# Giving the opening normalise-and-transpose pipeline its own staging buffers in a gated conv/pool hybrid layer kernel

A Trainium2 kernel in raw Bass for eight cores, reviewed for correctness before it was run.

## The reference

~~~python
import jax, jax.numpy as jnp
from jax import lax
import numpy as np
D_MODEL = 1024
BATCH = 8
SEQ = 2048
DEPTH = 1
DEC_BATCH = 128
DEC_SEQ = 8
PAST_LEN = 16384
PAGE_SIZE = 128
D_CONV = D_MODEL
CONV_WIDTH = 3
POOL_WINDOWS = (2, 4, 8, 16)
N_POOL_GROUPS = len(POOL_WINDOWS)
D_POOL = D_MODEL
POOL_GROUP = D_POOL // N_POOL_GROUPS
POOL_BUF = max(POOL_WINDOWS) - 1
D_FF = 4 * D_MODEL
D_IN_ALL = 3 * D_CONV + D_POOL + 2 * D_MODEL
EPS = 1e-6
kernel_name = "gated_conv_pool_hybrid_step"
def rmsnorm(x, g):
    xf = x.astype(jnp.float32)
    r = lax.rsqrt(jnp.mean(xf * xf, axis=-1, keepdims=True) + EPS)
    return (xf * r * g.astype(jnp.float32)).astype(x.dtype)
def short_gated_conv(xv, b, c, buf, w_conv):
    T = xv.shape[1]
    z = c * xv
    zc = jnp.concatenate([buf.astype(z.dtype), z], axis=1)
    y = zc[:, 0:T] * w_conv[0]
    for k in range(1, CONV_WIDTH):
        y = y + zc[:, k:k + T] * w_conv[k]
    return b * y, zc[:, -(CONV_WIDTH - 1):]
def multiscale_pool(u, buf, start_pos, w_pool_group, pool_scale):
    Bsz, T, _ = u.shape
    uc = jnp.concatenate([buf.astype(u.dtype), u], axis=1)
    cs = jnp.cumsum(uc.astype(jnp.float32), axis=1)
    cs = jnp.concatenate([jnp.zeros((Bsz, 1, D_POOL), jnp.float32), cs], axis=1)
    pos = start_pos + jnp.arange(T, dtype=jnp.int32)
    uf = u.astype(jnp.float32)
    off = POOL_BUF + 1
    groups = []
    for gi, w in enumerate(POOL_WINDOWS):
        sl = slice(gi * POOL_GROUP, (gi + 1) * POOL_GROUP)
        win_sum = cs[:, off:off + T, sl] - cs[:, off - w:off - w + T, sl]
        count = jnp.minimum(w, pos + 1).astype(jnp.float32)[None, :, None]
        groups.append(win_sum / count - uf[:, :, sl])
    pooled = jnp.stack(groups, axis=2)
    y = jnp.einsum('btgi,gio->btgo', pooled, w_pool_group.astype(jnp.float32))
    y = y.reshape(Bsz, T, D_POOL) * pool_scale.astype(jnp.float32)
    return y.astype(u.dtype), uc[:, -POOL_BUF:]
def layer(x, conv_buf, pool_buf, start_pos, g_pre_mix, w_in, b_gate, w_conv, w_out_conv,
          w_pool_group, pool_scale, w_o, g_post_mix, g_pre_mlp, w_up, w_down, g_post_mlp):
    h = rmsnorm(x, g_pre_mix)
    p = h @ w_in
    o = 0
    xv = p[..., o:o + D_CONV]; o += D_CONV
    bg = p[..., o:o + D_CONV]; o += D_CONV
    cg = p[..., o:o + D_CONV]; o += D_CONV
    u = p[..., o:o + D_POOL]; o += D_POOL
    gate_pre = p[..., o:o + 2 * D_MODEL]
    ya, conv_new = short_gated_conv(xv, bg, cg, conv_buf, w_conv)
    ya = ya @ w_out_conv
    yb, pool_new = multiscale_pool(u, pool_buf, start_pos, w_pool_group, pool_scale)
    gates = jax.nn.sigmoid((gate_pre + b_gate).astype(jnp.float32)).astype(x.dtype)
    merged = gates[..., :D_MODEL] * ya + gates[..., D_MODEL:] * yb
    x = x + rmsnorm(merged @ w_o, g_post_mix)
    h2 = rmsnorm(x, g_pre_mlp)
    f = jnp.square(jax.nn.relu(h2 @ w_up)) @ w_down
    x = x + rmsnorm(f, g_post_mlp)
    return x, conv_new, pool_new
def setup_inputs(seed: int = 0) -> dict:
    key = jax.random.key(seed)
    ks = jax.random.split(key, 16)
    n = jax.random.normal
    f32 = jnp.float32
    return {
        "x_prompt": n(ks[0], (BATCH, SEQ, D_MODEL), f32),
        "x_sample": n(ks[1], (DEC_BATCH, DEC_SEQ, D_MODEL), f32),
        "state_conv": n(ks[2], (DEPTH, DEC_BATCH, CONV_WIDTH - 1, D_CONV), f32),
        "state_pool": n(ks[3], (DEPTH, DEC_BATCH, POOL_BUF, D_POOL), f32),
        "g_pre_mix": 1.0 + 0.05 * n(ks[4], (DEPTH, D_MODEL), f32),
        "w_in": n(ks[5], (DEPTH, D_MODEL, D_IN_ALL), f32) * D_MODEL ** -0.5,
        "b_gate": 0.1 * n(ks[6], (DEPTH, 2 * D_MODEL), f32),
        "w_conv": n(ks[7], (DEPTH, CONV_WIDTH, D_CONV), f32) * CONV_WIDTH ** -0.5,
        "w_out_conv": n(ks[8], (DEPTH, D_CONV, D_MODEL), f32) * D_CONV ** -0.5,
        "w_pool_group": n(ks[9], (DEPTH, N_POOL_GROUPS, POOL_GROUP, POOL_GROUP), f32) * POOL_GROUP ** -0.5,
        "pool_scale": 1.0 + 0.05 * n(ks[10], (DEPTH, D_POOL), f32),
        "w_o": n(ks[11], (DEPTH, D_MODEL, D_MODEL), f32) * D_MODEL ** -0.5,
        "g_post_mix": 1.0 + 0.05 * n(ks[12], (DEPTH, D_MODEL), f32),
        "g_pre_mlp": 1.0 + 0.05 * n(ks[13], (DEPTH, D_MODEL), f32),
        "w_up": n(ks[14], (DEPTH, D_MODEL, D_FF), f32) * D_MODEL ** -0.5,
        "w_down": n(ks[15], (DEPTH, D_FF, D_MODEL), f32) * D_FF ** -0.5,
        "g_post_mlp": 1.0 + 0.05 * n(jax.random.fold_in(key, 99), (DEPTH, D_MODEL), f32),
    }
def reference(x_prompt, x_sample, state_conv, state_pool, g_pre_mix, w_in, b_gate, w_conv,
              w_out_conv, w_pool_group, pool_scale, w_o, g_post_mix, g_pre_mlp, w_up, w_down,
              g_post_mlp):
    yp, ys = x_prompt, x_sample
    nb_p = x_prompt.shape[0]
    conv_p, pool_p, conv_s, pool_s = [], [], [], []
    for l in range(DEPTH):
        params = (g_pre_mix[l], w_in[l], b_gate[l], w_conv[l], w_out_conv[l], w_pool_group[l],
                  pool_scale[l], w_o[l], g_post_mix[l], g_pre_mlp[l], w_up[l], w_down[l],
                  g_post_mlp[l])
        zero_conv = jnp.zeros((nb_p, CONV_WIDTH - 1, D_CONV), x_prompt.dtype)
        zero_pool = jnp.zeros((nb_p, POOL_BUF, D_POOL), x_prompt.dtype)
        yp, cp, pp = layer(yp, zero_conv, zero_pool, 0, *params)
        ys, cs_, ps = layer(ys, state_conv[l], state_pool[l], PAST_LEN, *params)
        conv_p.append(cp); pool_p.append(pp); conv_s.append(cs_); pool_s.append(ps)
    new_conv_prompt = jnp.stack(conv_p, axis=0)
    new_pool_prompt = jnp.stack(pool_p, axis=0)
    new_conv_sample = jnp.stack(conv_s, axis=0)
    new_pool_sample = jnp.stack(pool_s, axis=0)
    return (yp, ys, new_conv_prompt, new_pool_prompt, new_conv_sample, new_pool_sample)
~~~

## The kernel before

This version produced NaN or inf:

~~~text
NonfiniteError: PS has 223 nan elements, 0.170135498046875%
~~~

~~~python
import numpy as np
from contextlib import ExitStack
import concourse.bass as bass
import concourse.mybir as mybir
from concourse.bass_utils import run_bass_kernel_spmd
F32 = mybir.dt.float32
BF16 = mybir.dt.bfloat16
ALU = mybir.AluOpType
AF = mybir.ActivationFunctionType
SZ = {F32: 4, BF16: 2}
D = 1024
KC = 8
DFF = 4096
EPS = 1e-6
NCORES = 8
POOL_W = (2, 4, 8, 16)
def _prod(xs):
    r = 1
    for x in xs:
        r *= int(x)
    return r
class _Op:
    __slots__ = ("eng", "fn", "deps", "signal", "pos", "dma", "name", "sig", "wait_val")
    def __init__(self, eng, fn, name):
        self.eng = eng
        self.fn = fn
        self.deps = set()
        self.signal = True
        self.pos = None
        self.dma = None
        self.name = name
        self.sig = None
        self.wait_val = None
class Prog:
    ENG = ("pe", "act", "dve", "pool", "sp")
    def __init__(self, nc):
        self.nc = nc
        self.engs = {"pe": nc.tensor, "act": nc.scalar, "dve": nc.vector,
                     "pool": nc.gpsimd, "sp": nc.sync}
        self.streams = {e: [] for e in self.ENG}
        self.recs = {}
        self.dma_cnt = {}
        self.out_dmas = []
    @staticmethod
    def _iv(ap):
        t = ap.tensor
        if type(t).__name__.startswith("DRam"):
            return None
        esz = SZ[ap.dtype]
        pbytes = _prod(t.shape[1:]) * SZ[t.dtype]
        off = int(ap.offset) * esz
        lo = off % pbytes
        dims = list(ap.ap)
        p0 = off // pbytes
        p1 = p0 + ((int(dims[0][1]) - 1) * abs(int(dims[0][0])) * esz) // pbytes + 1
        fd = sorted([(abs(int(st)) * esz, int(cnt)) for (st, cnt) in dims[1:] if int(cnt) > 1], key=lambda d: -d[0])
        def rec(base, ds):
            if not ds:
                return [(base, base + esz)]
            inner = esz + sum((c - 1) * s_ for s_, c in ds[1:])
            s0, c0 = ds[0]
            if s0 >= 2 * inner and c0 <= 32:
                out = []
                for i in range(c0):
                    out += rec(base + i * s0, ds[1:])
                return out
            return [(base, base + esz + sum((c - 1) * s_ for s_, c in ds))]
        ivs = rec(lo, fd)
        if len(ivs) > 64:
            ivs = [(lo, lo + esz + sum((c - 1) * s_ for s_, c in fd))]
        return t.name, ivs, p0, p1
    def _acc(self, op, ap, is_write):
        iv = self._iv(ap)
        if iv is None:
            return
        key, ivs, p0, p1 = iv
        for (lo, hi) in ivs:
            self._acc1(op, key, lo, hi, p0, p1, is_write)
    def _acc1(self, op, key, lo, hi, p0, p1, is_write):
        recs = self.recs.get(key, [])
        new = []
        for r in recs:
            rlo, rhi, rop, rw, rp0, rp1 = r
            if rhi <= lo or rlo >= hi or rp1 <= p0 or rp0 >= p1:
                new.append(r)
                continue
            if (is_write or rw) and rop is not op:
                op.deps.add(rop)
            cov = rlo >= lo and rhi <= hi and rp0 >= p0 and rp1 <= p1
            if is_write and cov:
                continue
            if (not is_write) and (not rw) and rop.dma is None and op.dma is None \
                    and rop.eng == op.eng and cov:
                continue
            new.append(r)
        new.append((lo, hi, op, is_write, p0, p1))
        self.recs[key] = new
    def add(self, eng, fn, reads=(), writes=(), signal=True, name="", dma=None):
        op = _Op(eng, fn, name)
        op.signal = signal
        op.dma = dma
        for ap in reads:
            if ap is not None and not isinstance(ap, (int, float)):
                self._acc(op, ap, False)
        for ap in writes:
            self._acc(op, ap, True)
        op.pos = len(self.streams[eng])
        self.streams[eng].append(op)
        return op
    def dma(self, q, out, in_, semkey, name="", is_output=False, deps=(), **kw):
        cnt = self.dma_cnt.get(semkey, 0) + 16
        self.dma_cnt[semkey] = cnt
        op = self.add(q, lambda e: e.dma_start(out=out, in_=in_, **kw), reads=[in_], writes=[out],
                      name=name, dma=(semkey, cnt))
        op.deps.update(deps)
        if is_output:
            self.out_dmas.append(op)
        return op
    def mm(self, out, lhsT, rhs, start, stop, signal=None):
        sig = stop if signal is None else signal
        return self.add("pe", lambda e: e.matmul(out, lhsT, rhs, start=start, stop=stop),
                        reads=[lhsT, rhs], writes=[out], signal=sig, name="mm")
    def tr(self, out, in_, ident, signal=True):
        return self.add("pe", lambda e: e.transpose(out, in_, ident), reads=[in_, ident], writes=[out],
                        signal=signal, name="tr")
    def act(self, out, in_, func, bias=None, scale=None, accum_out=None, name="act"):
        kw = {}
        if bias is not None:
            kw["bias"] = bias
        if scale is not None:
            kw["scale"] = scale
        if accum_out is not None:
            kw["accum_out"] = accum_out
        rd = [in_] + [x for x in (bias, scale) if x is not None and not isinstance(x, (int, float))]
        wr = [out] + ([accum_out] if accum_out is not None else [])
        return self.add("act", lambda e: e.activation(out, in_, func, **kw), reads=rd, writes=wr, name=name)
    def tt(self, eng, out, in0, in1, op, name="tt"):
        return self.add(eng, lambda e: e.tensor_tensor(out, in0, in1, op), reads=[in0, in1], writes=[out], name=name)
    def ts(self, eng, out, in0, s1, s2, op0, op1=None, name="ts"):
        rd = [in0] + [x for x in (s1, s2) if x is not None and not isinstance(x, (int, float))]
        if op1 is None:
            return self.add(eng, lambda e: e.tensor_scalar(out, in0, s1, s2, op0), reads=rd, writes=[out], name=name)
        return self.add(eng, lambda e: e.tensor_scalar(out, in0, s1, s2, op0, op1), reads=rd, writes=[out], name=name)
    def stt(self, eng, out, in0, scalar, in1, op0, op1, name="stt"):
        rd = [in0, in1] + ([scalar] if not isinstance(scalar, (int, float)) else [])
        return self.add(eng, lambda e: e.scalar_tensor_tensor(out, in0, scalar, in1, op0, op1),
                        reads=rd, writes=[out], name=name)
    def copy(self, eng, out, in_, name="copy"):
        if eng == "act":
            return self.act(out, in_, AF.Identity, name=name)
        return self.add(eng, lambda e: e.tensor_copy(out, in_), reads=[in_], writes=[out], name=name)
    def memset(self, eng, out, val, name="memset"):
        return self.add(eng, lambda e: e.memset(out, val), writes=[out], name=name)
    def emit(self, stack):
        nc = self.nc
        sems = {}
        for e in ("pe", "act", "dve", "pool"):
            sems[e] = stack.enter_context(nc.semaphore("s_" + e))
        for k in self.dma_cnt:
            sems[("dma", k)] = stack.enter_context(nc.semaphore("d_" + str(k)))
        fin = _Op("sp", None, "final")
        fin.deps = set(self.out_dmas)
        self.streams["sp"].append(fin)
        for e in self.ENG:
            c = 0
            for op in self.streams[e]:
                if op.dma is None and op.fn is not None and op.signal:
                    c += 1
                    op.sig = c
            nxt = None
            for op in reversed(self.streams[e]):
                if op.dma is None and op.fn is not None:
                    if op.signal:
                        nxt = op.sig
                    op.wait_val = nxt
        nwait = 0
        for e in self.ENG:
            eng = self.engs[e]
            waited = {}
            for op in self.streams[e]:
                need = {}
                for d in op.deps:
                    if d.dma is not None:
                        key = ("dma", d.dma[0])
                        val = d.dma[1]
                    else:
                        if d.eng == "pe" and e == "pe":
                            continue
                        key = d.eng
                        val = d.wait_val
                        assert val is not None, (d.name, op.name)
                    if waited.get(key, 0) >= val:
                        continue
                    if need.get(key, 0) < val:
                        need[key] = val
                for key, val in need.items():
                    waited[key] = val
                    eng.wait_ge(sems[key], val)
                    nwait += 1
                if op.fn is not None:
                    ins = op.fn(eng)
                    if op.dma is not None:
                        ins.then_inc(sems[("dma", op.dma[0])], 16)
                    elif op.signal:
                        ins.then_inc(sems[e], 1)
        return nwait
def _view(t, boff, dt, shape):
    n = _prod(shape)
    esz = SZ[dt]
    assert boff % 4 == 0
    e0 = boff // 2
    e1 = e0 + n * esz // 2
    ap = t[:, e0:e1]
    if dt != BF16:
        ap = ap.bitcast(dt)
    if len(shape) == 2:
        ap = ap.rearrange("p (a b) -> p a b", b=shape[1])
    elif len(shape) == 3:
        ap = ap.rearrange("p (a b c) -> p a b c", b=shape[1], c=shape[2])
    return ap
NTILE_A = 8
NTILE_B = 9
JORDER = (6, 7, 4, 5, 2, 3, 0, 1)
class Ring:
    def __init__(self, P, buf, nslots, plan, load):
        self.P = P
        self.buf = buf
        self.plan = plan
        self.load = load
        self.spare = list(range(nslots))
        self.slot = {}
        self.nxt = 0
        self.limit = 0
    def pump(self):
        while self.nxt < min(len(self.plan), self.limit) and self.spare:
            s = self.spare.pop(0)
            key = self.plan[self.nxt]
            assert key not in self.slot, key
            self.slot[key] = s
            self.load(key, self.buf[:, s * 1024:(s + 1) * 1024], s)
            self.nxt += 1
    def view(self, key, shape):
        assert key in self.slot, (key, self.nxt, len(self.slot))
        return _view(self.buf, self.slot[key] * 2048, BF16, shape)
    def lhs(self, key):
        return self.view(key, [8, 128])
    def rhs(self, key):
        return self.view(key, [2, 512])
    def free(self, key):
        self.spare.append(self.slot.pop(key))
        self.pump()
class Banks:
    def __init__(self):
        self.t = 0
        self.back = [(-8 + b) for b in range(8)]
        self.out = [False] * 8
    def one(self):
        b = min((x for x in range(8) if not self.out[x]), key=lambda x: self.back[x])
        self.out[b] = True
        return b
    def pair(self):
        b = min((x for x in range(0, 8, 2) if not (self.out[x] or self.out[x + 1])),
                key=lambda x: max(self.back[x], self.back[x + 1]))
        self.out[b] = self.out[b + 1] = True
        return b
    def give(self, *bs):
        for b in bs:
            assert self.out[b]
            self.t += 1
            self.back[b] = self.t
            self.out[b] = False
def build_program():
    nc = bass.Bass("TRN2", target_bir_lowering=False)
    P = Prog(nc)
    NP = 1024
    NSEQ = 16
    TMAX = NP + 128
    def din(name, shape):
        return nc.dram_tensor(name, list(shape), F32, kind="ExternalInput").ap()
    def dout(name, shape):
        return nc.dram_tensor(name, list(shape), F32, kind="ExternalOutput").ap()
    x_p = din("x_p", [2 * NP, D])
    x_s = din("x_s", [128, D])
    xbT = din("xbT", [128, KC, TMAX])
    scT = din("scT", [128, KC, 32])
    spT = din("spT", [128, KC, 240])
    cst = din("cst", [128, 64])
    g_post_mix = din("g_post_mix", [D])
    g_post_mlp = din("g_post_mlp", [D])
    w_in = din("w_in", [48, 128, 1024])
    w_oc = din("w_oc", [8, 128, 1024])
    w_pg = din("w_pg", [128, 4, 2, 256])
    w_o = din("w_o", [8, 128, 1024])
    w_up = din("w_up", [32, 128, 1024])
    w_dn = din("w_dn", [32, 128, 1024])
    y_p = dout("y_p", [2 * NP, D])
    y_s = dout("y_s", [128, D])
    ncpT = dout("ncpT", [128, KC, 2])
    nppT = dout("nppT", [128, KC, 15])
    ncsT = dout("ncsT", [128, KC, 32])
    npsT = dout("npsT", [128, KC, 240])
    wd_bf = nc.dram_tensor("wd_bf", [32, 128, 1024], BF16, kind="Internal").ap()
    stack = ExitStack()
    with stack:
        A_ACT = 0
        A_AP = 1 * KC * TMAX * 2
        A_PL = 2 * KC * TMAX * 2
        A_MG = 3 * KC * TMAX * 2
        A_X1 = 32 * TMAX * 2
        A_H = A_X1 + NTILE_B * 4096
        A_END = A_H + KC * TMAX * 2
        AR = stack.enter_context(nc.sbuf_tensor("AR", [128, A_END // 2], BF16))
        NSLOT = 22
        WS = stack.enter_context(nc.sbuf_tensor("WS", [128, NSLOT * 1024], BF16))
        WPG = stack.enter_context(nc.sbuf_tensor("WPG", [128, 4, 2, 256], BF16))
        TM = stack.enter_context(nc.sbuf_tensor("TM", [128, 20608 // 2], BF16))
        GBC = stack.enter_context(nc.sbuf_tensor("GBC", [128, 2, D], F32))
        IDB = stack.enter_context(nc.sbuf_tensor("IDB", [128, 128], BF16))
        IDF = stack.enter_context(nc.sbuf_tensor("IDF", [128, 128], F32))
        CS = stack.enter_context(nc.sbuf_tensor("CS", [128, 66], F32))
        STT_ = stack.enter_context(nc.sbuf_tensor("STAT", [128, 64], F32))
        ZST = stack.enter_context(nc.sbuf_tensor("ZST", [128, KC, 2], F32))
        UST = stack.enter_context(nc.sbuf_tensor("UST", [128, KC, 15], F32))
        FAC = stack.enter_context(nc.sbuf_tensor("FAC", [128, 5, 16], F32))
        PS = stack.enter_context(nc.psum_tensor("PS", [128, 8, 512], F32))
        hT = _view(AR, A_H, BF16, [KC, TMAX])
        ApT = _view(AR, A_AP, BF16, [KC, TMAX])
        plT = _view(AR, A_PL, BF16, [KC, TMAX])
        mgT = _view(AR, A_MG, BF16, [KC, TMAX])
        actT = _view(AR, A_ACT, BF16, [32, TMAX])
        x1 = _view(AR, A_X1, F32, [NTILE_B, D])
        def tmv(off, dt, shape):
            return _view(TM, off, dt, shape)
        ZC = [_view(AR, i * 4104, F32, [1026]) for i in range(2)]
        UC = [_view(AR, 8208 + i * 4156, F32, [1039]) for i in range(2)]
        ZSX = [_view(AR, 16520 + i * 640, F32, [16, 10]) for i in range(2)]
        XV = [tmv(i * 2048, F32, [512]) for i in range(2)]
        TCV = [tmv(4096 + i * 2048, F32, [512]) for i in range(2)]
        PB = tmv(8192, F32, [527])
        QB = tmv(10304, F32, [527])
        SG = [tmv(12416 + i * 2048, F32, [512]) for i in range(4)]
        TMPC = _view(AR, 17800, F32, [16])
        S0 = A_X1 + 5 * 4096
        SPT = _view(AR, S0, F32, [KC, 16, 15])
        SCT = _view(AR, S0 + 7680, F32, [KC, 32])
        ZSO = _view(AR, S0 + 8704, F32, [KC, 32])
        USX = [_view(AR, S0 + 9728 + i * 1472, F32, [16, 23]) for i in range(2)]
        PSX = _view(AR, S0 + 12672, F32, [16, 23])
        QSX = _view(AR, S0 + 14144, F32, [16, 23])
        XT = [tmv(i * 4096, F32, [D]) for i in range(2)]
        XN = [tmv(8192 + i * 2048, BF16, [D]) for i in range(2)]
        JUNK = tmv(12288, BF16, [D])
        RL = [tmv(14336 + i * 2048, F32, [512]) for i in range(3)]
        F0 = [tmv(8192 + i * 2048, F32, [512]) for i in range(5)]
        JNK5 = tmv(18432, BF16, [D])
        XQ = tmv(0, F32, [D])
        Y1 = [tmv(4096 + i * 2048, F32, [512]) for i in range(2)]
        C_GPM = 0
        C_GPL = 8
        C_BG = 16
        C_WC = 32
        C_PS = 56
        def cs(col, n=1):
            return CS[:, col:col + n]
        stat_ctr = [0]
        def stat():
            i = stat_ctr[0] % 64
            stat_ctr[0] += 1
            return i, STT_[:, i:i + 1]
        banks = Banks()
        ctr = {}
        def rot(key, n):
            i = ctr.get(key, 0)
            ctr[key] = i + 1
            return i % n
        def mean_sq(out_junk, src):
            i, ss = stat()
            P.act(out_junk, src, AF.Square, scale=1.0 / 32.0, accum_out=ss, name="sq")
            return i, ss
        def rstd(ss, bias=None):
            P.act(ss, ss, AF.Sqrt, bias=cs(64) if bias is None else bias, name="sqrt")
            P.add("dve", lambda e: e.reciprocal(ss, ss), reads=[ss], writes=[ss], name="rstd")
        conv_of = {}
        gates = {}
        def load(key, dst, slot):
            kind = key[1]
            if kind == "in":
                src = w_in[key[2]]
            elif kind == "oc":
                src = w_oc[key[2]]
            elif kind == "o":
                src = w_o[key[2]]
            elif kind == "up":
                src = w_up[key[2]]
            else:
                src = wd_bf[key[2]]
            deps = [conv_of[key[2] // 4]] if kind == "dn" else []
            deps += gates.get(key, [])
            P.dma("pool", dst, src, "w%d" % slot, name="wload", deps=deps)
        plan = []
        for ps_i in range(2):
            for j in JORDER:
                plan += [(ps_i, "in", q * 8 + j) for q in range(4)]
            for m in JORDER:
                plan += [(ps_i, "in", 32 + m), (ps_i, "in", 40 + m), (ps_i, "oc", m)]
            plan += [(ps_i, "o", i) for i in range(8)]
            plan += [(ps_i, "up", f) for f in range(32)]
            plan += [(ps_i, "dn", q) for q in range(16)]
            plan += [(ps_i, "dn", 16 + q) for q in range(16)]
            plan += [(ps_i + 10, "dn", q) for q in range(16)]
        W = Ring(P, WS, NSLOT, plan, load)
        def wd_conv(c):
            conv_of[c] = P.dma("pool", wd_bf[4 * c:4 * c + 4].rearrange("u p f -> (u p) f"),
                               w_dn[4 * c:4 * c + 4].rearrange("u p f -> (u p) f"), "wdc%d" % c, name="wdconv")
        P.memset("pool", IDF[:, :], 0.0)
        P.add("pool", lambda e: e.affine_select(out=IDF[:, :], in_=IDF[:, :], compare_op=ALU.not_equal,
                                                fill=1.0, base=0, pattern=[[-1, 128]], channel_multiplier=1),
              reads=[IDF[:, :]], writes=[IDF[:, :]], name="ident")
        P.dma("act", CS[:, 0:64], cst[:, :], "const")
        P.memset("pool", CS[:, 64:65], EPS)
        xld = []
        for i in range(NTILE_A):
            xld.append(P.dma("sp", x1[:, i, :], x_p[i * 128:(i + 1) * 128, :], "x%d" % i, name="xload"))
        gates[plan[3]] = [xld[2]]
        gates[plan[4]] = [xld[4]]
        W.limit = len(plan)
        W.pump()
        P.add("pool", lambda e: e.iota(FAC[:, 4, :], pattern=[[1, 16]], base=1, channel_multiplier=0,
                                       allow_small_or_imprecise_dtypes=True),
              writes=[FAC[:, 4, :]], name="iota")
        P.copy("dve", IDB[:, :], IDF[:, :])
        def late_consts():
            for g, w in enumerate(POOL_W):
                P.ts("dve", FAC[:, g, :], FAC[:, 4, :], float(w), None, ALU.min)
                P.add("dve", lambda e, g=g: e.reciprocal(FAC[:, g, :], FAC[:, g, :]),
                      reads=[FAC[:, g, :]], writes=[FAC[:, g, :]], name="recip")
                P.ts("dve", FAC[:, g, :], FAC[:, g, :], float(w), None, ALU.mult)
                P.ts("dve", cs(C_PS + 2 * g, 2), cs(C_PS + 2 * g, 2), 1.0 / w, None, ALU.mult)
        def transposes(xn, dst, col0, gcol):
            b = banks.one()
            pb = PS[:, b, :].bitcast(BF16)
            for k in range(KC):
                P.tr(pb[:, k * 128:(k + 1) * 128], xn[:, k * 128:(k + 1) * 128], IDB[:, :], signal=(k == KC - 1))
            gb = bass.AP(CS, gcol, [[66, 128], [1, KC], [0, 128]])
            P.tt("dve", dst[:, :, col0:col0 + 128], pb.rearrange("p (k t) -> p k t", t=128), gb, ALU.mult,
                 name="evacT")
            banks.give(b)
        def lhs_mm(b, key, jcols, src, c0, n, poff=0):
            w = W.lhs(key)
            for k in range(KC):
                P.mm(PS[:, b, poff:poff + n], w[:, k, :], src[:, k, c0:c0 + n], start=(k == 0), stop=(k == KC - 1))
        for ps_i in range(2):
            last = ps_i == 1
            NT = NTILE_B if last else NTILE_A
            tgs = [(0, 512, "p"), (512, 512, "p")] + ([(NP, 128, "s")] if last else [])
            tin = [x_p[ps_i * NP + i * 128:ps_i * NP + (i + 1) * 128, :] for i in range(8)] + [x_s[:, :]]
            tout = [y_p[ps_i * NP + i * 128:ps_i * NP + (i + 1) * 128, :] for i in range(8)] + [y_s[:, :]]
            pend = []
            def flush():
                while pend:
                    pend.pop(0)()
            def seg_head(j, seg, bx, bc):
                c0, n, kind = seg
                xv = XV[rot("xv", 2)]
                tcv = TCV[rot("tcv", 2)]
                if kind == "p":
                    zc = ZC[JORDER.index(j) % 2]
                    if c0 == 0:
                        if last:
                            P.copy("dve", zc[:, 0:2], ZST[:, j, :])
                        else:
                            P.memset("dve", zc[:, 0:2], 0.0)
                    zs = lambda a, n=n: zc[:, c0 + a:c0 + a + n]
                    sh = lambda ap: ap
                else:
                    zc = ZSX[JORDER.index(j) % 2]
                    P.copy("dve", zc[:, :, 0:2], SCT[:, j, :].rearrange("p (s t) -> p s t", t=2))
                    zs = lambda a: zc[:, :, a:a + 8]
                    sh = lambda ap: ap.rearrange("p (s t) -> p s t", t=8)
                xv_, tcv_ = sh(xv[:, 0:n]), sh(tcv[:, 0:n])
                P.act(xv_, sh(PS[:, bx, 0:n]), AF.Identity, name="xv")
                P.tt("dve", zs(2), sh(PS[:, bc, 0:n]), xv_, ALU.mult, name="z")
                banks.give(bx, bc)
                P.act(tcv_, zs(0), AF.Identity, scale=cs(C_WC + j), name="cv0")
                return zc, zs, sh, tcv_
            def seg_tail(j, seg, bb, st):
                c0, n, kind = seg
                zc, zs, sh, tcv_ = st
                P.stt("dve", tcv_, zs(1), cs(C_WC + 8 + j), tcv_, ALU.mult, ALU.add, name="cv1")
                P.stt("dve", tcv_, zs(2), cs(C_WC + 16 + j), tcv_, ALU.mult, ALU.add, name="cv2")
                P.tt("dve", sh(ApT[:, j, c0:c0 + n]), sh(PS[:, bb, 0:n]), tcv_, ALU.mult, name="Ap")
                banks.give(bb)
                if kind == "s":
                    P.copy("dve", ZSO[:, j, :].rearrange("p (s t) -> p s t", t=2), zc[:, :, 8:10])
                elif c0 == 512:
                    P.copy("dve", ZST[:, j, :], zc[:, 1024:1026])
            def u_head(j, seg, bu):
                c0, n, kind = seg
                if kind == "p":
                    uc = UC[JORDER.index(j) % 2]
                    if c0 == 0:
                        if last:
                            P.copy("dve", uc[:, 0:15], UST[:, j, :])
                        else:
                            P.memset("dve", uc[:, 0:15], 0.0)
                    P.act(uc[:, 15 + c0:15 + c0 + n], PS[:, bu, 0:n], AF.Identity, name="u")
                else:
                    uc = USX[JORDER.index(j) % 2]
                    P.copy("pool", uc[:, :, 0:15], SPT[:, j, :, :])
                    P.act(uc[:, :, 15:23], PS[:, bu, 0:n].rearrange("p (s t) -> p s t", t=8), AF.Identity, name="u")
                banks.give(bu)
                return uc
            def u_tail(j, seg, uc):
                c0, n, kind = seg
                g = j // 2
                w = POOL_W[g]
                if kind == "p":
                    eng = "dve"
                    u = lambda a, b: uc[:, c0 + a:c0 + b]
                    p_ = lambda a, b: PB[:, a:b]
                    q_ = lambda a, b: QB[:, a:b]
                    E = 15 + n
                    outv = plT[:, j, c0:c0 + n]
                else:
                    eng = "pool"
                    u = lambda a, b: uc[:, :, a:b]
                    p_ = lambda a, b: PSX[:, :, a:b]
                    q_ = lambda a, b: QSX[:, :, a:b]
                    E = 23
                    outv = plT[:, j, c0:c0 + n].rearrange("p (s t) -> p s t", t=8)
                if w == 2:
                    P.tt(eng, outv, u(14, E - 1), u(15, E), ALU.subtract, name="pool2")
                else:
                    P.tt(eng, p_(1, E), u(1, E), u(0, E - 1), ALU.add, name="s2")
                    P.tt(eng, q_(3, E), p_(3, E), p_(1, E - 2), ALU.add, name="s4")
                    sw = q_
                    if w >= 8:
                        P.tt(eng, p_(7, E), q_(7, E), q_(3, E - 4), ALU.add, name="s8")
                        sw = p_
                    if w >= 16:
                        P.tt(eng, q_(15, E), p_(15, E), p_(7, E - 8), ALU.add, name="s16")
                        sw = q_
                    P.stt("dve", outv, u(15, E), -float(w), sw(15, E), ALU.mult, ALU.add, name="pooled")
                if kind == "p" and c0 == 0 and not last:
                    if w == 2:
                        P.memset("dve", plT[:, j, 0:1], 0.0)
                    else:
                        nf = w - 1
                        P.tt("dve", TMPC[:, 0:nf], sw(15, 15 + nf), FAC[:, g, 0:nf], ALU.mult)
                        P.stt("dve", plT[:, j, 0:nf], uc[:, 15:15 + nf], -float(w), TMPC[:, 0:nf],
                              ALU.mult, ALU.add)
                if kind == "p" and c0 == 512:
                    P.copy("act", UST[:, j, :], uc[:, 1024:1039])
                if kind == "s":
                    P.copy("act", SPT[:, j, :, :], uc[:, :, 8:23])
            def seg_post(j, seg, bx, bc, bb, bu):
                st = seg_head(j, seg, bx, bc)
                uc = u_head(j, seg, bu) if bu is not None else None
                flush()
                seg_tail(j, seg, bb, st)
                if uc is not None:
                    pend.append(lambda: u_tail(j, seg, uc))
            if last:
                P.dma("sp", SPT[:, :, :, :], spT.rearrange("p k (s t) -> p k s t", t=15), "spt")
                P.dma("sp", SCT[:, :, :], scT[:, :, :], "sct")
            for ji, j in enumerate(JORDER):
                keys = [(ps_i, "in", q * 8 + j) for q in range(4)]
                if ps_i == 0 and ji == 0:
                    prepped = {}
                    def prep(i):
                        _, ss = mean_sq(JUNK, x1[:, i, :])
                        rstd(ss)
                        xn = XN[i % 2]
                        if i % 2 == 0:
                            P.ts("dve", xn, x1[:, i, :], ss, None, ALU.mult, name="xn")
                        else:
                            P.act(xn, x1[:, i, :], AF.Identity, scale=ss, name="xn")
                        prepped[i] = xn
                    prep(0)
                    prep(1)
                    for half in range(2):
                        bx, bc, bb = banks.one(), banks.one(), banks.one()
                        for i in range(half * 4, half * 4 + 4):
                            transposes(prepped.pop(i), hT, i * 128, C_GPM)
                            if i + 2 < NTILE_A:
                                prep(i + 2)
                            for b, q in ((bx, 0), (bc, 2), (bb, 1)):
                                lhs_mm(b, keys[q], None, hT, i * 128, 128, poff=(i % 4) * 128)
                            if i == 5:
                                bu = banks.one()
                                lhs_mm(bu, keys[3], None, hT, 0, 512)
                                uc0 = u_head(j, tgs[0], bu)
                                late_consts()
                                u_tail(j, tgs[0], uc0)
                        st = seg_head(j, tgs[half], bx, bc)
                        seg_tail(j, tgs[half], bb, st)
                    bu = banks.one()
                    lhs_mm(bu, keys[3], None, hT, 512, 512)
                    uc0 = u_head(j, tgs[1], bu)
                    pend.append(lambda j=j, uc0=uc0: u_tail(j, tgs[1], uc0))
                    P.dma("pool", WPG[:, :, :, :], w_pg[:, :, :, :], "wpg")
                    P.dma("sp", GBC[:, 0, :], bass.AP(g_post_mix.tensor, 0, [[0, 128], [1, D]]), "gbc0")
                    P.dma("sp", GBC[:, 1, :], bass.AP(g_post_mlp.tensor, 0, [[0, 128], [1, D]]), "gbc1")
                else:
                    for seg in tgs:
                        c0, n, kind = seg
                        bs = []
                        for q in (0, 2, 1, 3):
                            b = banks.one()
                            lhs_mm(b, keys[q], None, hT, c0, n)
                            bs.append(b)
                        seg_post(j, seg, *bs)
                for k_ in keys:
                    W.free(k_)
                if ps_i == 0 and ji >= 1:
                    wd_conv(ji - 1)
            for mi, m in enumerate(JORDER):
                g = m // 2
                kc_, kp_, ko_ = (ps_i, "in", 32 + m), (ps_i, "in", 40 + m), (ps_i, "oc", m)
                for seg in tgs:
                    c0, n, kind = seg
                    b1, b2 = banks.one(), banks.one()
                    lhs_mm(b1, kc_, None, hT, c0, n)
                    lhs_mm(b2, kp_, None, hT, c0, n)
                    if mi == 0 and c0 == 0:
                        flush()
                    s1, s2 = SG[2 * rot("sg", 2)][:, 0:n], None
                    s2 = SG[2 * ((ctr["sg"] - 1) % 2) + 1][:, 0:n]
                    P.act(s1, PS[:, b1, 0:n], AF.Sigmoid, bias=cs(C_BG + m), name="sig1")
                    P.act(s2, PS[:, b2, 0:n], AF.Sigmoid, bias=cs(C_BG + 8 + m), name="sig2")
                    banks.give(b1, b2)
                    bA, bB = banks.one(), banks.one()
                    lhs_mm(bA, ko_, None, ApT, c0, n)
                    for c in range(2):
                        P.mm(PS[:, bB, 0:n], WPG[:, g, c, (m % 2) * 128:(m % 2 + 1) * 128],
                             plT[:, 2 * g + c, c0:c0 + n], start=(c == 0), stop=(c == 1))
                    P.tt("dve", s1, PS[:, bA, 0:n], s1, ALU.mult, name="mA")
                    P.stt("dve", s2, PS[:, bB, 0:n], cs(C_PS + m), s2, ALU.mult, ALU.mult, name="mB")
                    banks.give(bA, bB)
                    P.tt("dve", mgT[:, m, c0:c0 + n], s1, s2, ALU.add, name="merge")
                for k_ in (kc_, kp_, ko_):
                    W.free(k_)
                if ps_i == 0 and mi == 0:
                    wd_conv(7)
                if last:
                    if mi == 0:
                        P.dma("sp", ncpT[:, :, :], ZST[:, :, :], "so0", is_output=True)
                        P.dma("sp", nppT[:, :, :], UST[:, :, :], "so1", is_output=True)
                        P.dma("sp", ncsT[:, :, :], ZSO[:, :, :], "so2", is_output=True)
                        P.dma("sp", npsT.rearrange("p k (s t) -> p k s t", t=15), SPT[:, :, :, :], "so3",
                              is_output=True)
                        for i in range(5):
                            P.dma("sp", x1[:, i, :], tin[i], "x%d" % i, name="xload")
                    if mi == 3:
                        for i in range(5, NT):
                            P.dma("sp", x1[:, i, :], tin[i], "x%d" % i, name="xload")
            def s4_unit(f, seg):
                c0, n, kind = seg
                b = banks.one()
                lhs_mm(b, (ps_i, "up", f), None, hT, c0, n)
                rl = RL[rot("rl", 3)][:, 0:n]
                P.act(rl, PS[:, b, 0:n], AF.Relu, name="relu")
                banks.give(b)
                P.tt("dve", actT[:, f, c0:c0 + n], rl, rl, ALU.mult, name="sqr")
            s3 = {}
            def s3_mm(i):
                b = banks.pair()
                for nh in range(2):
                    for ki, k in enumerate(JORDER):
                        P.mm(PS[:, b + nh, :], mgT[:, k, i * 128:(i + 1) * 128],
                             W.rhs((ps_i, "o", nh * 4 + k // 2))[:, k % 2, :], start=(ki == 0), stop=(ki == KC - 1))
                pm = bass.AP(PS, b * 512, [[4096, 128], [1, D]])
                _, ss = mean_sq(JUNK, pm)
                rstd(ss)
                xt = XT[i % 2]
                P.stt("dve", xt, pm, ss, GBC[:, 0, :], ALU.mult, ALU.mult, name="mixn")
                banks.give(b, b + 1)
                P.tt("pool", x1[:, i, :], x1[:, i, :], xt, ALU.add, name="x1")
            def s3_norm(i):
                _, ss = mean_sq(JUNK, x1[:, i, :])
                rstd(ss)
                xn = XN[i % 2]
                P.ts("dve", xn, x1[:, i, :], ss, None, ALU.mult, name="xn")
                s3[i] = xn
            def s3_T(i):
                transposes(s3.pop(i), hT, i * 128, C_GPL)
            for i in range(NT):
                s3_mm(i)
                if i >= 1:
                    s3_norm(i - 1)
                if i >= 3:
                    s3_T(i - 3)
            for i in range(8):
                W.free((ps_i, "o", i))
            s3_T(NT - 3)
            s4_unit(0, tgs[0])
            s3_norm(NT - 1)
            s4_unit(1, tgs[0])
            s4_unit(2, tgs[0])
            s3_T(NT - 2)
            s4_unit(3, tgs[0])
            s4_unit(4, tgs[0])
            s4_unit(5, tgs[0])
            s3_T(NT - 1)
            s4_unit(6, tgs[0])
            s4_unit(7, tgs[0])
            for f in range(32):
                for seg in tgs:
                    if not (f < 8 and seg[0] == 0):
                        s4_unit(f, seg)
                W.free((ps_i, "up", f))
            steps = []
            if not last:
                nx_tin = [x_p[NP + i * 128:NP + (i + 1) * 128, :] for i in range(8)] + [x_s[:, :]]
                for (a, n) in ((0, 512), (512, 512), (1024, 128)):
                    P.dma("pool", hT[:, :, a:a + n], xbT[:, :, a:a + n], "xbt%d" % a, name="xbT")
                rb = {}
                def st_load(i):
                    P.dma("sp", XQ, nx_tin[i], "xq", name="xstat")
                def st_sq(i):
                    rb["s"] = mean_sq(JNK5, XQ)
                    rstd(rb["s"][1])
                def st_bc(i):
                    if i % 4 == 0:
                        rb["b"] = banks.one()
                    c = (i % 4) * 128
                    P.mm(PS[:, rb["b"], c:c + 128], bass.AP(STT_, rb["s"][0], [[64, 128], [0, 128]]), IDF[:, :],
                         start=True, stop=True)
                    if i % 4 == 3 or i == NTILE_B - 1:
                        a = (i // 4) * 512
                        n = c + 128
                        for k in range(KC):
                            P.stt("dve", hT[:, k, a:a + n], hT[:, k, a:a + n], cs(C_GPM + k), PS[:, rb["b"], 0:n],
                                  ALU.mult, ALU.mult, name="hsc")
                        banks.give(rb["b"])
                def at(i, f):
                    return lambda: f(i)
                for i in range(NTILE_B):
                    steps += [at(i, st_load), None, at(i, st_sq), at(i, st_bc)]
            unit = [0]
            def tick():
                if steps and unit[0] >= 2:
                    s_ = steps.pop(0)
                    if s_ is not None:
                        s_()
                unit[0] += 1
            if not last:
                groups = [([4, 5, 6, 7], [(0, 0), (1, 0)]), ([0, 1, 2, 3], [(1, 0), (0, 10)])]
            else:
                groups = [([4, 5, 6, 7, 8], [(0, 0), (1, 0)]), ([0, 1, 2, 3], [(1, 0), (0, 10)])]
            for gi, (G, halves) in enumerate(groups):
                ssA = {}
                for hi, (nh, v) in enumerate(halves):
                    reused = gi == 0 and hi == 1
                    bk = {i: banks.one() for i in G}
                    keys = [(ps_i + v, "dn", nh * 16 + q) for q in range(16)]
                    final = last and gi == 1 and hi == 1
                    def mm2(i, q, sig):
                        w = W.rhs(keys[q])
                        for kk in range(2):
                            P.mm(PS[:, bk[i], :], actT[:, q * 2 + kk, i * 128:(i + 1) * 128], w[:, kk, :],
                                 start=(q == 0 and kk == 0), stop=(q == 15 and kk == 1),
                                 signal=(kk == 1 and (sig or q == 15)))
                    def post(i):
                        b = bk[i]
                        pm = PS[:, b, :]
                        _, ss = mean_sq(JNK5[:, 0:512], pm)
                        gi_ = G.index(i)
                        if hi == 0:
                            P.copy("dve", F0[gi_], pm, name="f0")
                            banks.give(b)
                            P.ts("dve", ss, ss, EPS, None, ALU.add, name="ssa")
                            ssA[i] = ss
                        else:
                            rstd(ss, ssA[i])
                            a0, a1 = (1 - nh) * 512, nh * 512
                            y1 = Y1[rot("y1", 2)]
                            P.stt("dve", y1, pm, ss, GBC[:, 1, a1:a1 + 512], ALU.mult, ALU.mult, name="mlpn1")
                            banks.give(b)
                            P.stt("dve", F0[gi_], F0[gi_], ss, GBC[:, 1, a0:a0 + 512], ALU.mult, ALU.mult, name="mlpn0")
                            P.tt("pool", x1[:, i, a1:a1 + 512], x1[:, i, a1:a1 + 512], y1, ALU.add, name="y1")
                            P.tt("dve", x1[:, i, a0:a0 + 512], x1[:, i, a0:a0 + 512], F0[gi_], ALU.add, name="y0")
                            P.dma("sp", tout[i], x1[:, i, :], "yo%d" % i, name="ystore", is_output=True)
                    if final:
                        for i in G:
                            for q in range(16):
                                mm2(i, q, False)
                            post(i)
                    else:
                        for q in range(16):
                            tick()
                            for i in G:
                                mm2(i, q, i == G[-1])
                            if not reused:
                                W.free(keys[q])
                        for i in G:
                            post(i)
            while steps:
                tick()
        P.emit(stack)
    return nc
_NC_CACHE = {}
def kernel(**inputs):
    f = lambda a: np.ascontiguousarray(np.asarray(a, dtype=np.float32))
    x_prompt = f(inputs["x_prompt"])
    x_sample = f(inputs["x_sample"])
    state_conv = f(inputs["state_conv"])
    state_pool = f(inputs["state_pool"])
    def cols(w):
        w = f(w)
        return f(w.reshape(8, 128, -1, 128).transpose(2, 1, 0, 3)).reshape(-1, 128, 1024)
    def rows(w):
        w = f(w)
        return f(w.reshape(-1, 2, 128, 2, 512).transpose(3, 0, 2, 1, 4)).reshape(-1, 128, 1024)
    def chan(a):
        a = f(a)
        return f(a.reshape(-1, 8, 128).transpose(2, 1, 0))
    cst = np.concatenate([f(inputs["g_pre_mix"]).reshape(8, 128), f(inputs["g_pre_mlp"]).reshape(8, 128),
                          f(inputs["b_gate"]).reshape(16, 128), f(inputs["w_conv"]).reshape(24, 128),
                          f(inputs["pool_scale"]).reshape(8, 128)], axis=0).T
    shared = {
        "cst": f(cst),
        "g_post_mix": f(inputs["g_post_mix"]).reshape(D),
        "g_post_mlp": f(inputs["g_post_mlp"]).reshape(D),
        "w_in": cols(inputs["w_in"][0]),
        "w_oc": cols(inputs["w_out_conv"][0]),
        "w_pg": f(f(inputs["w_pool_group"])[0].reshape(4, 2, 128, 256).transpose(2, 0, 1, 3)),
        "w_o": rows(inputs["w_o"][0]),
        "w_up": cols(inputs["w_up"][0]),
        "w_dn": rows(inputs["w_down"][0]),
    }
    in_maps = []
    for c in range(NCORES):
        m = dict(shared)
        m["x_p"] = x_prompt[c]
        m["x_s"] = f(x_sample[16 * c:16 * (c + 1)]).reshape(128, D)
        m["xbT"] = chan(np.concatenate([m["x_p"][1024:], m["x_s"]], axis=0))
        m["scT"] = chan(state_conv[0, 16 * c:16 * (c + 1)].reshape(32, D))
        m["spT"] = chan(state_pool[0, 16 * c:16 * (c + 1)].reshape(240, D))
        in_maps.append(m)
    if "nc" not in _NC_CACHE:
        _NC_CACHE["nc"] = build_program()
    nc = _NC_CACHE["nc"]
    res = run_bass_kernel_spmd(nc, in_maps, core_ids=list(range(NCORES)))
    R = res.results
    def rows_of(name, c):
        a = np.asarray(R[c][name])
        return a.transpose(2, 1, 0).reshape(-1, D)
    y_prompt = np.stack([R[c]["y_p"] for c in range(NCORES)], axis=0)
    y_sample = np.concatenate([R[c]["y_s"].reshape(16, 8, D) for c in range(NCORES)], axis=0)
    ncp = np.stack([rows_of("ncpT", c) for c in range(NCORES)], axis=0)[None]
    npp = np.stack([rows_of("nppT", c) for c in range(NCORES)], axis=0)[None]
    ncs = np.concatenate([rows_of("ncsT", c).reshape(16, 2, D) for c in range(NCORES)], axis=0)[None]
    nps = np.concatenate([rows_of("npsT", c).reshape(16, 15, D) for c in range(NCORES)], axis=0)[None]
    return (y_prompt.astype(np.float32), y_sample.astype(np.float32), ncp.astype(np.float32),
            npp.astype(np.float32), ncs.astype(np.float32), nps.astype(np.float32))
~~~

## The change

In the first pass, the normalised bf16 input tiles are staged before the PE transposes them into `hT`. They shared scratch in `TM` with the pooling buffers `PB` and `QB`, which the first channel block now uses while two tiles are still waiting. The change stages these tiles in two 2 KiB buffers `XN0` at the start of the `mgT` region of `AR`, which is idle until the merge phase. The later post-mix normalisation keeps the `XN` buffers in `TM`.

~~~diff
--- before.py
+++ after.py
@@ -348,8 +348,9 @@
         PSX = _view(AR, S0 + 12672, F32, [16, 23])
         QSX = _view(AR, S0 + 14144, F32, [16, 23])
         XT = [tmv(i * 4096, F32, [D]) for i in range(2)]
         XN = [tmv(8192 + i * 2048, BF16, [D]) for i in range(2)]
+        XN0 = [_view(AR, A_MG + i * 2048, BF16, [D]) for i in range(2)]
         JUNK = tmv(12288, BF16, [D])
         RL = [tmv(14336 + i * 2048, F32, [512]) for i in range(3)]
         F0 = [tmv(8192 + i * 2048, F32, [512]) for i in range(5)]
         JNK5 = tmv(18432, BF16, [D])
@@ -569,9 +570,9 @@
                     prepped = {}
                     def prep(i):
                         _, ss = mean_sq(JUNK, x1[:, i, :])
                         rstd(ss)
-                        xn = XN[i % 2]
+                        xn = XN0[i % 2]
                         if i % 2 == 0:
                             P.ts("dve", xn, x1[:, i, :], ss, None, ALU.mult, name="xn")
                         else:
                             P.act(xn, x1[:, i, :], AF.Identity, scale=ss, name="xn")
~~~

## The check

The check is the build for the chip, then a run in the instruction-level simulator with its race detector on. The run must end, and the outputs must be finite and agree with the reference within bounds. The ways it can end:

A. it passes
B. a data race: two accesses to the same memory (SBUF, PSUM or DRAM) that nothing orders, a PSUM bank conflict among them
C. a semaphore race: a wait that different increments can meet, or an increment or clear that is not ordered with a wait and can change what the wait sees
D. deadlock or hang: instructions wait on each other for ever, whether the build finds the cycle, the simulator stops, or the run times out
E. NaN or inf turns up in an output or on the way
F. wrong values: finite, but they differ from the reference by more than the check allows
G. a read of memory that was never written or still holds another tile's data, or an access out of bounds
H. the build refuses the kernel: no space, an operand or instruction that the hardware rules do not allow, or a check of the builder such as low-precision accumulation
I. the chip stops the program with an error

## The review, before the run

**The old NaN.** `XN` covers TM bytes 8192–12288, `PB` 8192–10300 and `QB` 10304–12412. At `i == 5`, `prep(7)` has run, so tiles 6 and 7 are staged. `u_tail(j, tgs[0], uc0)` with j=6 (w=16) then writes `PB` and `QB` over both. Reading fp32 low halves as bf16 explains 223 NaNs in a 128×1024 bf16 bank view.

**The new buffers.** `A_MG` = 3·18432 = 55296, so `XN0` covers 55296–59392.
- `plT` ends at 55296, `x1` starts at 73728, and `ZC`/`UC`/`TMPC` lie below 18432. Nothing live overlaps.
- `mgT` is first written in the merge loop. `_acc` orders those writes on key `AR` behind the transposes.
- Reuse is safe in program order: `transposes(prepped.pop(i), ...)` precedes `prep(i + 2)`, so two buffers suffice.
- `JUNK` (12288–14336) overlaps the tail of `QB`, but no `prep` follows the `u_tail` at i=5.

**Deadlock.** Dependencies point backwards in program order. An unsignalled PE op resolves to the next signalled PE op. The weight ring's plan order, its frees and `conv_of` are consistent over 22 slots.

**Semaphores.** There is one semaphore per weight slot, tile or store, and waits use cumulative values. Safe.

**PSUM.** Groups at different columns of a bank in the first block each finish before the next starts, so a `start` clears no open sum. In `post` with `hi == 0`, ACT Square and the DVE copy read the same bank unordered. The PSUM page of the Trainium skill counts that as a collision on silicon, but no write is involved, so a race detector is less likely to report it.

**Layouts and pooling.** `cols`, `rows`, the `FAC` correction, the 1/w fold into `pool_scale` and the state slices match the reference. SBUF totals about 209 KB of 213 KB, with nothing newly allocated.

**Post-mix normalisation: the place to trust least.** It still uses the two-entry `XN`:

`if i >= 1: s3_norm(i - 1)` then `if i >= 3: s3_T(i - 3)`

`s3_norm` takes `xn = XN[i % 2]`. Tiles i−1 and i−3 have the same parity, and the norm comes first in program order. Trace:
- i=1: norm(0) writes XN[0].
- i=2: norm(1) writes XN[1].
- i=3: norm(2) writes XN[0], then `s3_T(0)` transposes XN[0], which now holds tile 2.
- i=4: norm(3) writes XN[1], then `s3_T(1)` transposes tile 3.

This continues through i=NT−1. With NT=8, `hT` tiles 0–4 receive the normalised tiles 2–6. With NT=9, tiles 0–5 receive tiles 2–7.

After the loop, `s3_T(NT-3)` runs before `s3_norm(NT-1)`, so the last three tiles are right. A lag of three with the norm issued first needs three buffers; two buffers suit a lag of two.

The tracker does not help. It orders norm(2) after norm(0) as a write after write, and T(0) after norm(2) as a read after write. The overwritten value is simply lost, with no race, hang or NaN. The data are finite, correctly normalised rows of other tokens.

The effect is large. For 5 of 8 prompt tiles in pass 0 and 6 of 8 in pass 1, the MLP sees another tile's `h2`. Its RMS-normalised output, of order one, is added to the wrong rows of `y_p`. No bf16-sized tolerance absorbs that. The conv and pool states and `y_s` (tile 8) are unaffected. The earlier NaN stopped the run before any comparison could show this.

Chances: A 3%, B 4%, C 1%, D 1%, E 1%, F 88%, G 1%, H 0.5%, I 0.5%.

Forecast: F

## The result

The version failed with a data race.

~~~text
PsumBankConflict: PSUM bank conflict (core 0): DVE READ(PS) and the earlier Activation READ(PS) both use PSUM bank 7, partitions 0-31, and nothing orders them: the earlier instruction is Activation instruction #212 and engine DVE is only synchronized with Activation instructions through #211. Two engines may not access one 2048-byte PSUM bank within the same 32-partition quadrant at the same time, reads included and whether or not their bytes overlap (here partitions 0-127 on Activation and 0-127 on DVE): the bank is one single-ported RAM per partition and the hardware does not arbitrate. On trn2 the NEFF runs to completion and NRT reports TRAINIUM_NC_ERROR_TYPE_PSUM_COLLISION (NRT_EXEC_COMPLETED_WITH_ERR, code 1004), a colliding read can return corrupted data and a colliding Activation or DVE write is mostly dropped; measured for every pairing of a PE write, an Activation read or write and a DVE read or write in one block, clean across quadrants and across banks. Order the two with a semaphore wait, or put them on different banks. (neuron-cc's scheduler fences such pairs, in a pass concourse does not run; Tile serializes the accesses to each PSUM bank.)
Prior Instruction I-6857 : ACT Activation out=[dt.bfloat16@TM_set+9216:[[10304, 128], [1, 512]], dt.float32@STAT_set+27:[[64, 128], [1, 1]]] in=[dt.float32@PS_set+3584:[[4096, 128], [1, 512]], 0, 0.03125, 0] func=ActivationFunctionType.Square  update:S[s_act]++1
Current Instruction I-8516 : DVE TensorCopy out=[dt.float32@TM_set+2048:[[5152, 128], [1, 512]]] in=[dt.float32@PS_set+3584:[[4096, 128], [1, 512]]]  update:S[s_dve]++1
~~~

## The repair

A later version passed the same check. Against the failing version:

~~~diff
--- before.py
+++ after.py
@@ -687,10 +687,10 @@
                 transposes(s3.pop(i), hT, i * 128, C_GPL)
             for i in range(NT):
                 s3_mm(i)
+                if i >= 3:
+                    s3_T(i - 3)
                 if i >= 1:
                     s3_norm(i - 1)
-                if i >= 3:
-                    s3_T(i - 3)
             for i in range(8):
                 W.free((ps_i, "o", i))
             s3_T(NT - 3)
@@ -765,11 +765,13 @@
                     def post(i):
                         b = bk[i]
                         pm = PS[:, b, :]
-                        _, ss = mean_sq(JNK5[:, 0:512], pm)
                         gi_ = G.index(i)
                         if hi == 0:
                             P.copy("dve", F0[gi_], pm, name="f0")
                             banks.give(b)
+                            pm = F0[gi_]
+                        _, ss = mean_sq(JNK5[:, 0:512], pm)
+                        if hi == 0:
                             P.ts("dve", ss, ss, EPS, None, ALU.add, name="ssa")
                             ssA[i] = ss
                         else:
~~~

## Which parts matter

Each of these was run through the same check:

- only the part of the repair at lines 690 to 693 (from `if i >= 1:`) of the failing version: failed with a data race, as before
- only the part of the repair at lines 773 to 773 (from `P.ts("dve", ss, ss, EPS, None, ALU.add, name="ssa")`) of the failing version: failed with a data race, as before
- the repair without its part at lines 690 to 693 (from `if i >= 1:`) of the failing version: gave wrong values ("output 0 (8, 2048, 1024): relative error 6.175e-01 (under 2e-2 is asked for); farthest at (7, 566, 365): 4.5571160316467285 for -2.4440791606903076 / output 1 (128, 8, 1024): relative error 4.624e-03 (under 2e-2 is asked for); farthest at (34, 4, 135): 1.0916041135787964 for 1.0497158765792847 / output 2 (1, 8, 2, 1024): relative error 4.055e-03 (under 2e-2 is asked for); farthest at (0, 1, 1, 836): 6.794505596160889 for 6.822540283203125")
- the repair without its part at lines 768 to 768 (from `_, ss = mean_sq(JNK5[:, 0:512], pm)`) of the failing version: failed with a data race, as before

## Why

**The fault.** In `post`, when `hi == 0`, two engines read one PSUM bank and nothing orders them:

- `_, ss = mean_sq(JNK5[:, 0:512], pm)` issues a Square on ACT that reads `PS[:, b, :]`.
- `P.copy("dve", F0[gi_], pm, name="f0")` reads the same bank on DVE.

Both depend on the tile's last matmul. Neither depends on the other, because the tracker adds an edge only under `if (is_write or rw) and rop is not op:`. Two reads of `PS` give no edge. The first DVE op that waits for this Square is `P.ts("dve", ss, ss, EPS, None, ALU.add, name="ssa")`, and it comes after the copy.

**Placing the message.**
- Element 3584 of `PS` is 7·512, so the bank is 7.
- The copy's fp32 element 2048 of `TM` is byte 8192, which is `F0[0]`, so `G.index(i)` is 0.
- The accumulator is slot 27 of `STAT`. Before the first `post`, `prep` takes 8 slots and the post-mix stage takes 16. The 16 ticks of the first half pop 14 steps, which include three `st_sq` calls. That makes 27 slots, numbered 0 to 26.
- The Square with slot 27 is therefore that of `post(4)` in pass 0, first group, first half. Its copy is the DVE instruction that the tool names.

"Only synchronized with Activation instructions through #211" fits this too. The ACT instruction just before this Square is the Sqrt of the third `st_sq`, and the `reciprocal` in `rstd` makes DVE wait for it.

The other places where ACT and DVE read one bank are ordered through `ss`. In `s3_mm`, and in `post` with `hi == 1`, the DVE op takes `ss` as a scalar after the Sqrt on ACT and the reciprocal.

The change did not touch `post`. By the code, the pair was already in the earlier version, which stopped on the NaN.

**What the repair does.** The second hunk copies the bank to `F0[gi_]` first, sets `pm = F0[gi_]`, and only then squares. With `hi == 0`, DVE is now the bank's only reader. The Square reads SBUF, and the tracker orders it after the copy as a read after a write. This cures the conflict and does not merely hide it, because ACT no longer reads the bank in that branch.

The runs show that removing the early `mean_sq` is needed. Removing it without adding the new lines was not run; by the code, `ss` would then be undefined in `post`.
- With the early `mean_sq` left in place, the run still raced.
- With only the lines before the `ssa` op added, it still raced.
- With both edits but without the first hunk, the race was gone.

**The second fault.** The first hunk has nothing to do with the race: alone, it still raced. It cures a separate error that the race hid. `s3_norm(i - 1)` overwrites `XN[(i - 1) % 2]` before `s3_T(i - 3)` transposes the same buffer. Without this hunk, output 0 had a relative error of 6.175e-01, farthest at row 566. That row lies in tile 4 of pass 0, which received tile 6. Both hunks are needed to pass.

**Not settled.** No run shows whether the old version would have raced once past its NaN. Adding a wait between the two reads, instead of moving the Square to SBUF, is not run.

## On a chip

Yes, if the two reads overlap in time, which is plausible because both become ready on the same matmul; no timing was shown. The Trainium skill's PSUM page reports that a ScalarE read and a VectorE read of one bank and quadrant, run so as to overlap, raised the collision error on every execute and mostly returned wrong data, so both the sum of squares and the `F0` copy are at risk.

## The review in hindsight

The review found the racing pair and still chose F. The step that went wrong is: "but no write is involved, so a race detector is less likely to report it." It assumed without checking that the detector probably looks only for pairs with a write. The check's own list puts a PSUM bank conflict under data races, and the review had just cited the page that counts reads against reads.

It also did not weigh the order of failure. The conflict arises inside the MLP of pass 0, while wrong values can be judged only after the run ends. A reported race therefore comes before F however certain F is. Four percent for B did not fit a pair that it had itself called unordered.

Its trace of `XN` in the post-mix stage was right. The repair without the first hunk gave wrong values in output 0, with the farthest element in one of the tiles it listed, and output 1 was within bounds as it predicted. That was the second fault, not the first to show.

## What to carry to other kernels

For each PSUM bank, list every reader by engine, and require an ordering edge even between two reads when they are by different engines and within the same 32-partition quadrant: a dependency tracker that skips read-after-read gives none. For a statistic on ACT beside an evacuation on DVE, check what orders the two reads: for example, the evacuation takes the statistic as an operand, or there is an explicit wait, or the statistic reads the SBUF copy instead of the bank. When a fix removes an early stop, expect older faults behind it, and rank them by when the run would meet them, with comparison against the reference last.
